# Shorter range over which Pool shares the weight-split subtraction with the Vector engine, with the Pool unit loop bounded separately

A Trainium2 kernel in raw Bass, reviewed for correctness before it was run.

## The reference

~~~python
import jax, jax.numpy as jnp
from jax import lax
import numpy as np
import math
D_MODEL = 1024
BATCH = 1
SEQ = 256
DEPTH = 1
CHUNK = 64
EXPAND = 2
E_A = EXPAND * D_MODEL // 2
E_B = EXPAND * D_MODEL // 2
A_GROUPS = 8
A_BLOCK = 128
B_GROUPS = 8
CONV_WIDTH = 31
PLE_DIM = 256
NORM_EPS = 1e-6
LN_EPS = 1e-5
N_IN = 3 * E_A + 3 * E_B + 2 * D_MODEL
SPLIT_IDX = [E_A, 2 * E_A, 3 * E_A, 3 * E_A + E_B, 3 * E_A + 2 * E_B,
             3 * E_A + 3 * E_B, 3 * E_A + 3 * E_B + D_MODEL]
def _rmsnorm(x, g):
    xf = x.astype(jnp.float32)
    y = xf * lax.rsqrt(jnp.mean(xf * xf, axis=-1, keepdims=True) + NORM_EPS)
    return (y * g.astype(jnp.float32)).astype(x.dtype)
def _normalize(x):
    xf = x.astype(jnp.float32)
    mu = jnp.mean(xf, axis=-1, keepdims=True)
    var = jnp.mean(jnp.square(xf - mu), axis=-1, keepdims=True)
    return (xf - mu) * lax.rsqrt(var + LN_EPS)
def _chunk_causal_mask():
    c = jnp.arange(A_BLOCK) // CHUNK
    return c[:, None] >= c[None, :]
def _spatial_gating_branch(u, v, z, ln_g, ln_b, ws, bs):
    b_, s_, _ = v.shape
    v = (_normalize(v) * ln_g.astype(jnp.float32) + ln_b.astype(jnp.float32)).astype(u.dtype)
    ws = jnp.where(_chunk_causal_mask()[None], ws, jnp.zeros_like(ws))
    vb = v.reshape(b_, s_ // A_BLOCK, A_BLOCK, A_GROUPS, E_A // A_GROUPS)
    mixed = jnp.einsum('gij,bnjgc->bnigc', ws, vb) + bs.T[:, :, None]
    mixed = mixed.reshape(b_, s_, E_A)
    return u * mixed * jax.nn.silu(z)
def _conformer_conv_branch(a, a_gate, z, conv_w, conv_b, gn_g, gn_b):
    h = a * jax.nn.sigmoid(a_gate)
    h = lax.conv_general_dilated(
        h, conv_w[:, None, :].astype(h.dtype), window_strides=(1,),
        padding=[(CONV_WIDTH - 1, 0)], dimension_numbers=('NWC', 'WIO', 'NWC'),
        feature_group_count=E_B) + conv_b
    b_, s_, _ = h.shape
    hn = _normalize(h.reshape(b_, s_, B_GROUPS, E_B // B_GROUPS)).reshape(b_, s_, E_B)
    hn = (hn * gn_g.astype(jnp.float32) + gn_b.astype(jnp.float32)).astype(a.dtype)
    return jax.nn.silu(hn) * jax.nn.silu(z)
def first_inputs(seed: int = 0) -> dict:
    key = jax.random.key(seed)
    ks = jax.random.split(key, 20)
    f32 = jnp.float32
    nrm = lambda k, shape, scale: jax.random.normal(k, shape, f32) * scale
    return {
        "x": nrm(ks[0], (BATCH, SEQ, D_MODEL), 1.0),
        "p": nrm(ks[1], (DEPTH, BATCH, SEQ, PLE_DIM), 1.0),
        "norm_g": 1.0 + nrm(ks[2], (DEPTH, D_MODEL), 0.05),
        "w_in": nrm(ks[3], (DEPTH, D_MODEL, N_IN), D_MODEL ** -0.5),
        "b_in": nrm(ks[4], (DEPTH, N_IN), 0.02),
        "a_ln_g": 1.0 + nrm(ks[5], (DEPTH, E_A), 0.05),
        "a_ln_b": nrm(ks[6], (DEPTH, E_A), 0.02),
        "a_ws": nrm(ks[7], (DEPTH, A_GROUPS, A_BLOCK, A_BLOCK), A_BLOCK ** -0.5),
        "a_bs": 1.0 + nrm(ks[8], (DEPTH, A_GROUPS, A_BLOCK), 0.1),
        "b_conv_w": nrm(ks[9], (DEPTH, CONV_WIDTH, E_B), CONV_WIDTH ** -0.5),
        "b_conv_b": nrm(ks[10], (DEPTH, E_B), 0.02),
        "b_gn_g": 1.0 + nrm(ks[11], (DEPTH, E_B), 0.05),
        "b_gn_b": nrm(ks[12], (DEPTH, E_B), 0.02),
        "w_pa": nrm(ks[13], (DEPTH, E_A, D_MODEL), E_A ** -0.5),
        "w_pb": nrm(ks[14], (DEPTH, E_B, D_MODEL), E_B ** -0.5),
        "w_out": nrm(ks[15], (DEPTH, D_MODEL, D_MODEL), D_MODEL ** -0.5),
        "ple_norm_g": 1.0 + nrm(ks[16], (DEPTH, D_MODEL), 0.05),
        "w_ple_gate": nrm(ks[17], (DEPTH, D_MODEL, D_MODEL), D_MODEL ** -0.5),
        "w_ple": nrm(ks[18], (DEPTH, PLE_DIM, D_MODEL), PLE_DIM ** -0.5),
        "final_g": 1.0 + nrm(ks[19], (D_MODEL,), 0.05),
    }
def first_block(x, p, norm_g, w_in, b_in, a_ln_g, a_ln_b, a_ws, a_bs, b_conv_w, b_conv_b,
              b_gn_g, b_gn_b, w_pa, w_pb, w_out, ple_norm_g, w_ple_gate, w_ple, final_g):
    for i in range(DEPTH):
        h = _rmsnorm(x, norm_g[i])
        proj = jnp.einsum('bsd,dn->bsn', h, w_in[i]) + b_in[i]
        u, v, za, ab, ab_gate, zb, g_a, g_b = jnp.split(proj, SPLIT_IDX, axis=-1)
        y_a = _spatial_gating_branch(jax.nn.gelu(u), jax.nn.gelu(v), za,
                                     a_ln_g[i], a_ln_b[i], a_ws[i], a_bs[i])
        y_b = _conformer_conv_branch(ab, ab_gate, zb, b_conv_w[i], b_conv_b[i],
                                     b_gn_g[i], b_gn_b[i])
        merged = (jax.nn.sigmoid(g_a) * jnp.einsum('bse,ed->bsd', y_a, w_pa[i])
                  + jax.nn.sigmoid(g_b) * jnp.einsum('bse,ed->bsd', y_b, w_pb[i]))
        x = x + jnp.einsum('bsd,de->bse', merged, w_out[i])
        ple_gate = jax.nn.sigmoid(jnp.einsum('bsd,de->bse', _rmsnorm(x, ple_norm_g[i]), w_ple_gate[i]))
        x = x + ple_gate * jnp.einsum('bsk,kd->bsd', p[i], w_ple[i])
    return _rmsnorm(x, final_g)
HEAD_DIM = 64
N_HEADS_A = 8
N_HEADS_B = 8
D_A = N_HEADS_A * HEAD_DIM
D_B = N_HEADS_B * HEAD_DIM
N_IDX_HEADS = 8
IDX_DIM = 64
D_RNN = 512
N_RNN_BLOCKS = 8
RNN_BLOCK = D_RNN // N_RNN_BLOCKS
CONV_WIDTH_2 = 4
LRU_C = 8.0
D_FF = 4 * D_MODEL
MOBA_BLOCK = 256
MOBA_TOPK = 3
DSA_MAX_TOPK = 256
Q_BLOCK = 128
N_BUCKETS = 32
MAX_DISTANCE = 128
N_BRANCHES = 3
N_ATTN_HEADS = N_HEADS_A + N_HEADS_B
EPS = 1e-6
NEG = -1e30
IN_SPLITS = (D_A, D_A, D_A,
             D_B, D_B, D_B,
             N_IDX_HEADS * IDX_DIM,
             IDX_DIM,
             N_IDX_HEADS,
             D_RNN, D_RNN,
             N_BRANCHES * D_MODEL)
D_IN = sum(IN_SPLITS)
IN_OFFSETS = tuple(int(o) for o in np.cumsum(IN_SPLITS)[:-1])
def rms_norm(x, g):
    xf = x.astype(jnp.float32)
    y = xf * lax.rsqrt(jnp.mean(xf * xf, axis=-1, keepdims=True) + EPS)
    return (y * g.astype(jnp.float32)).astype(x.dtype)
def t5_bucket(dist):
    n = jnp.maximum(dist, 0)
    max_exact = N_BUCKETS // 2
    nf = jnp.maximum(n, 1).astype(jnp.float32)
    large = max_exact + (jnp.log(nf / max_exact) / math.log(MAX_DISTANCE / max_exact)
                         * (N_BUCKETS - max_exact)).astype(jnp.int32)
    large = jnp.minimum(large, N_BUCKETS - 1)
    return jnp.where(n < max_exact, n, large)
def moba_attention(q, k, v, bias_tab):
    B, S, H, dh = q.shape
    nb = -(-S // MOBA_BLOCK)
    pad = nb * MOBA_BLOCK - S
    kp = jnp.pad(k, ((0, 0), (0, pad), (0, 0), (0, 0)))
    vp = jnp.pad(v, ((0, 0), (0, pad), (0, 0), (0, 0)))
    kblk = kp.reshape(B, nb, MOBA_BLOCK, H, dh).transpose(0, 3, 1, 2, 4)
    vblk = vp.reshape(B, nb, MOBA_BLOCK, H, dh).transpose(0, 3, 1, 2, 4)
    kmean = jnp.mean(kblk, axis=3)
    n_sel = min(MOBA_TOPK, nb)
    scale = dh ** -0.5
    b_ix = jnp.arange(B)[:, None, None, None]
    h_ix = jnp.arange(H)[None, None, :, None]
    blk_ids = jnp.arange(nb)
    bias_t = bias_tab.T
    def one_block(qb):
        t0 = qb * Q_BLOCK
        cur = t0 // MOBA_BLOCK
        t = t0 + jnp.arange(Q_BLOCK)
        qq = lax.dynamic_slice_in_dim(q, t0, Q_BLOCK, axis=1)
        gate = jnp.einsum('bqhd,bhnd->bqhn', qq, kmean).astype(jnp.float32)
        gate = jnp.where(blk_ids < cur, gate, NEG)
        _, sel = lax.top_k(gate, n_sel)
        sel_ok = sel < cur
        kg = kblk[b_ix, h_ix, sel]
        vg = vblk[b_ix, h_ix, sel]
        s_past = jnp.einsum('bqhd,bqhnkd->bqhnk', qq, kg).astype(jnp.float32) * scale
        pos_past = sel[..., None] * MOBA_BLOCK + jnp.arange(MOBA_BLOCK)
        bias_past = bias_t[h_ix[..., None], t5_bucket(t[None, :, None, None, None] - pos_past)]
        s_past = jnp.where(sel_ok[..., None], s_past + bias_past, NEG)
        k_own = lax.dynamic_slice_in_dim(kp, cur * MOBA_BLOCK, MOBA_BLOCK, axis=1)
        v_own = lax.dynamic_slice_in_dim(vp, cur * MOBA_BLOCK, MOBA_BLOCK, axis=1)
        rel = t[:, None] - (cur * MOBA_BLOCK + jnp.arange(MOBA_BLOCK))[None, :]
        bias_own = bias_tab[t5_bucket(rel)].transpose(0, 2, 1)[None]
        s_own = jnp.einsum('bqhd,bkhd->bqhk', qq, k_own).astype(jnp.float32) * scale + bias_own
        s_own = jnp.where((rel >= 0)[None, :, None, :], s_own, NEG)
        logits = jnp.concatenate([s_past.reshape(B, Q_BLOCK, H, n_sel * MOBA_BLOCK), s_own], axis=-1)
        p = jax.nn.softmax(logits, axis=-1).astype(v.dtype)
        p_past = p[..., :n_sel * MOBA_BLOCK].reshape(B, Q_BLOCK, H, n_sel, MOBA_BLOCK)
        p_own = p[..., n_sel * MOBA_BLOCK:]
        return (jnp.einsum('bqhnk,bqhnkd->bqhd', p_past, vg)
                + jnp.einsum('bqhk,bkhd->bqhd', p_own, v_own))
    out = lax.map(one_block, jnp.arange(S // Q_BLOCK))
    return out.transpose(1, 0, 2, 3, 4).reshape(B, S, H * dh)
def dsa_attention(q, k, v, qi, ki, wi, bias_tab):
    B, S, H, dh = q.shape
    n_keep = min(DSA_MAX_TOPK, S // 4)
    scale = dh ** -0.5
    idx_scale = (N_IDX_HEADS ** -0.5) * (IDX_DIM ** -0.5)
    s_all = jnp.arange(S)
    def one_block(qb):
        t0 = qb * Q_BLOCK
        t = t0 + jnp.arange(Q_BLOCK)
        qq = lax.dynamic_slice_in_dim(q, t0, Q_BLOCK, axis=1)
        qiq = lax.dynamic_slice_in_dim(qi, t0, Q_BLOCK, axis=1)
        wq = lax.dynamic_slice_in_dim(wi, t0, Q_BLOCK, axis=1)
        dots = jnp.einsum('bqhd,bsd->bqhs', qiq, ki)
        score = jnp.einsum('bqh,bqhs->bqs', wq, jax.nn.relu(dots)).astype(jnp.float32) * idx_scale
        score = jnp.where((s_all[None, :] <= t[:, None])[None], score, NEG)
        _, idx = lax.top_k(score, n_keep)
        ok = idx <= t[None, :, None]
        kg = jax.vmap(lambda kk, ii: kk[ii])(k, idx)
        vg = jax.vmap(lambda vv, ii: vv[ii])(v, idx)
        bias = bias_tab[t5_bucket(t[None, :, None] - idx)].transpose(0, 1, 3, 2)
        logits = jnp.einsum('bqhd,bqkhd->bqhk', qq, kg).astype(jnp.float32) * scale + bias
        logits = jnp.where(ok[:, :, None, :], logits, NEG)
        p = jax.nn.softmax(logits, axis=-1).astype(v.dtype)
        return jnp.einsum('bqhk,bqkhd->bqhd', p, vg)
    out = lax.map(one_block, jnp.arange(S // Q_BLOCK))
    return out.transpose(1, 0, 2, 3, 4).reshape(B, S, H * dh)
def causal_depthwise_conv(x, w, b):
    S = x.shape[1]
    xp = jnp.pad(x, ((0, 0), (CONV_WIDTH_2 - 1, 0), (0, 0)))
    y = b
    for i in range(CONV_WIDTH_2):
        y = y + w[i] * xp[:, i:i + S]
    return y
def rg_lru(x, w_r, b_r, w_i, b_i, lam):
    B, S, C = x.shape
    xb = x.reshape(B, S, N_RNN_BLOCKS, RNN_BLOCK)
    r = jax.nn.sigmoid(jnp.einsum('bsnc,ncd->bsnd', xb, w_r).reshape(B, S, C) + b_r)
    i = jax.nn.sigmoid(jnp.einsum('bsnc,ncd->bsnd', xb, w_i).reshape(B, S, C) + b_i)
    log_a = -LRU_C * r.astype(jnp.float32) * jax.nn.softplus(-lam.astype(jnp.float32))
    a = jnp.exp(log_a)
    u = jnp.sqrt(-jnp.expm1(2.0 * log_a)) * (i * x).astype(jnp.float32)
    def combine(left, right):
        a1, b1 = left
        a2, b2 = right
        return a1 * a2, a2 * b1 + b2
    _, h = lax.associative_scan(combine, (a, u), axis=1)
    return h.astype(x.dtype)
def token_mixer(xn, w_in, conv_w, conv_b, w_r, b_r, w_i, b_i, lam, w_pa, w_pb, w_pc, w_o, rel_bias):
    B, S, _ = xn.shape
    proj = xn @ w_in
    (qa, ka, va, qb, kb, vb, qi, ki, wi, xc, yc, gates) = jnp.split(proj, IN_OFFSETS, axis=-1)
    heads_a = lambda z: z.reshape(B, S, N_HEADS_A, HEAD_DIM)
    heads_b = lambda z: z.reshape(B, S, N_HEADS_B, HEAD_DIM)
    y_a = moba_attention(heads_a(qa), heads_a(ka), heads_a(va), rel_bias[:, :N_HEADS_A])
    y_b = dsa_attention(heads_b(qb), heads_b(kb), heads_b(vb),
                        qi.reshape(B, S, N_IDX_HEADS, IDX_DIM), ki, wi, rel_bias[:, N_HEADS_A:])
    y_c = rg_lru(causal_depthwise_conv(xc, conv_w, conv_b), w_r, b_r, w_i, b_i, lam) * jax.nn.gelu(yc)
    g = jax.nn.sigmoid(gates).reshape(B, S, N_BRANCHES, D_MODEL)
    merged = g[:, :, 0] * (y_a @ w_pa) + g[:, :, 1] * (y_b @ w_pb) + g[:, :, 2] * (y_c @ w_pc)
    return merged @ w_o
def squared_relu_mlp(xn, w_up, w_down):
    return jnp.square(jax.nn.relu(xn @ w_up)) @ w_down
def second_inputs(seed: int = 0) -> dict:
    key = jax.random.key(seed)
    ks = jax.random.split(key, 20)
    f32 = jnp.float32
    nrm = lambda k, shape, s: jax.random.normal(k, shape, f32) * s
    u = jax.random.uniform(ks[10], (DEPTH, D_RNN), f32, minval=0.9, maxval=0.999)
    a = u ** (1.0 / LRU_C)
    lam = jnp.log(a) - jnp.log1p(-a)
    return {
        "x": nrm(ks[0], (BATCH, SEQ, D_MODEL), 1.0),
        "rel_bias": nrm(ks[1], (N_BUCKETS, N_ATTN_HEADS), 0.5),
        "norm_mix_g": 1.0 + nrm(ks[2], (DEPTH, D_MODEL), 0.05),
        "w_in": nrm(ks[3], (DEPTH, D_MODEL, D_IN), D_MODEL ** -0.5),
        "conv_w": nrm(ks[4], (DEPTH, CONV_WIDTH_2, D_RNN), CONV_WIDTH_2 ** -0.5),
        "conv_b": nrm(ks[5], (DEPTH, D_RNN), 0.02),
        "w_r": nrm(ks[6], (DEPTH, N_RNN_BLOCKS, RNN_BLOCK, RNN_BLOCK), RNN_BLOCK ** -0.5),
        "b_r": nrm(ks[7], (DEPTH, D_RNN), 0.1),
        "w_i": nrm(ks[8], (DEPTH, N_RNN_BLOCKS, RNN_BLOCK, RNN_BLOCK), RNN_BLOCK ** -0.5),
        "b_i": nrm(ks[9], (DEPTH, D_RNN), 0.1),
        "lru_lambda": lam,
        "w_pa": nrm(ks[11], (DEPTH, D_A, D_MODEL), D_A ** -0.5),
        "w_pb": nrm(ks[12], (DEPTH, D_B, D_MODEL), D_B ** -0.5),
        "w_pc": nrm(ks[13], (DEPTH, D_RNN, D_MODEL), D_RNN ** -0.5),
        "w_o": nrm(ks[14], (DEPTH, D_MODEL, D_MODEL), D_MODEL ** -0.5),
        "norm_mlp_g": 1.0 + nrm(ks[15], (DEPTH, D_MODEL), 0.05),
        "w_up": nrm(ks[16], (DEPTH, D_MODEL, D_FF), D_MODEL ** -0.5),
        "w_down": nrm(ks[17], (DEPTH, D_FF, D_MODEL), D_FF ** -0.5),
        "final_norm_g": 1.0 + nrm(ks[18], (D_MODEL,), 0.05),
    }
def second_block(x, rel_bias, norm_mix_g, w_in, conv_w, conv_b, w_r, b_r, w_i, b_i, lru_lambda,
              w_pa, w_pb, w_pc, w_o, norm_mlp_g, w_up, w_down, final_norm_g):
    for l in range(DEPTH):
        x = x + token_mixer(rms_norm(x, norm_mix_g[l]), w_in[l], conv_w[l], conv_b[l],
                            w_r[l], b_r[l], w_i[l], b_i[l], lru_lambda[l],
                            w_pa[l], w_pb[l], w_pc[l], w_o[l], rel_bias)
        x = x + squared_relu_mlp(rms_norm(x, norm_mlp_g[l]), w_up[l], w_down[l])
    return rms_norm(x, final_norm_g)
def setup_inputs(seed=0):
    out = dict(first_inputs(seed))
    for name, value in second_inputs(seed + 1).items():
        if name != "x":
            out[name + "_2"] = value
    return out
def reference(
    x, p, norm_g, w_in, b_in, a_ln_g, a_ln_b, a_ws, a_bs, b_conv_w, b_conv_b, b_gn_g, b_gn_b,
    w_pa, w_pb, w_out, ple_norm_g, w_ple_gate, w_ple, final_g, rel_bias_2, norm_mix_g_2, w_in_2,
    conv_w_2, conv_b_2, w_r_2, b_r_2, w_i_2, b_i_2, lru_lambda_2, w_pa_2, w_pb_2, w_pc_2, w_o_2,
    norm_mlp_g_2, w_up_2, w_down_2, final_norm_g_2,
):
    x = first_block(
        x, p, norm_g, w_in, b_in, a_ln_g, a_ln_b, a_ws, a_bs, b_conv_w, b_conv_b, b_gn_g,
        b_gn_b, w_pa, w_pb, w_out, ple_norm_g, w_ple_gate, w_ple, final_g,
    )
    return second_block(
        x, rel_bias_2, norm_mix_g_2, w_in_2, conv_w_2, conv_b_2, w_r_2, b_r_2, w_i_2, b_i_2,
        lru_lambda_2, w_pa_2, w_pb_2, w_pc_2, w_o_2, norm_mlp_g_2, w_up_2, w_down_2,
        final_norm_g_2,
    )
_drawn_inputs = setup_inputs
def setup_inputs(seed=0):
    import zlib
    import numpy as np
    out = dict(_drawn_inputs(seed))
    spreads = {}
    factors = {'b_in': 3.315,
     'a_ln_g': 3.936,
     'a_ln_b': 6.404,
     'b_conv_b': 4.24,
     'b_gn_g': 3.392,
     'b_gn_b': 6.577,
     'ple_norm_g': 9.977,
     'b_r_2': 8.0,
     'b_i_2': 7.289,
     'a_bs': 2.895}
    for name, (base, spread) in spreads.items():
        noise = np.random.default_rng([zlib.crc32(name.encode()), seed]).standard_normal(out[name].shape)
        drawn = base * np.exp(spread * noise) if base else spread * noise
        out[name] = __import__('jax').numpy.asarray(drawn.astype(out[name].dtype))
    for name, factor in factors.items():
        out[name] = (out[name] * factor).astype(out[name].dtype)
    return out
~~~

## The kernel before

This version passed the check below.

Parts that the change does not touch are left out, as marked.

~~~python
import numpy as np
import concourse.bass as bass
from concourse import mybir
from contextlib import ExitStack
F32 = mybir.dt.float32
F32R = mybir.dt.float32r
ALU = mybir.AluOpType
ACT = mybir.ActivationFunctionType
P = 128
S = 256
D = 1024
KD = D // P
NR = S // P
TAPS = 31
PAD = TAPS - 1
TAPS2 = 4
DH = 64
HEADS = 8
KEEP = 64
NT = 4
FF = 4096
BW = 384
COPIES = P // (2 * HEADS)
NEG = -1e30
TAKEN = -3e38
EPS = 1e-6
LN_EPS = 1e-5
IDX_SCALE = (HEADS ** -0.5) * (DH ** -0.5)
UW = 2048
SLOTS = 3
LRU_C = 8.0
C_BIN, C_NORM, C_CONVB, C_GNG, C_GNB, C_PLE, C_FIN, C_MIX = 0, 64, 72, 80, 88, 96, 104, 112
D_MLP, D_CW2, D_CB2, D_BR, D_BI, D_LAM, D_LNG, D_LNB = 0, 8, 24, 28, 32, 36, 40, 48
def plan_units():
    units = []
    for j in range(4):
        units += [("ab", j), ("ag", j)]
    for kind, n in (("v", 4), ("u", 4), ("za", 4), ("zb", 4), ("ga", 4), ("gb", 4), ("pa", 4), ("pb", 4),
                    ("ple", 1), ("out", 4), ("ple2", 1), ("gate", 4), ("qi", 2), ("ki", 1), ("xc", 2),
                    ("yc", 2), ("kb", 2), ("qb", 2), ("vb", 2), ("qa", 2), ("ka", 2), ("va", 2),
                    ("g2", 12), ("pc2", 2), ("pb2", 2), ("pa2", 2), ("wo", 4), ("up", 1)):
        units += [(kind, j) for j in range(n)]
    for j in range(15):
        units += [("up", j + 1), ("down", j)]
    return units + [("down", 15)]
UNITS = plan_units()
FIRST = {}
for _c, (_kind, _j) in enumerate(UNITS):
    if _j == 0:
        FIRST[_kind] = _c
ACT_DRAINS = ("ab", "ag", "v", "u", "za", "zb", "ga", "gb", "up")
DVE_DRAINS = ("pa", "pb", "out", "gate", "qi", "ki", "xc", "yc", "kb", "qb", "vb", "qa", "ka", "va", "g2",
              "pc2", "pb2", "pa2", "wo")
TAPS_A_STEP = 9
GN_AT = 22
POOL_WORDS = 1024
SHARED_END = 64
IDX_AT = 54
TOP_AT = 58
LRU_AT = 58
HEAD_AT = 64
ALONE_FROM, ALONE_END = 3, FIRST["gb"]
UP0 = FIRST["up"]
LOOP0 = UP0 + 1
LOOP_PAIRS = 15
PAIRS_A_TURN = 3
def shared(c):
    return c < SHARED_END and UNITS[c][0] not in ("ki", "ple", "ple2")
def pool_alone(c):
    return ALONE_FROM <= c < ALONE_END
def pool_count(c):
    return sum(shared(b) * (1 + pool_alone(b)) for b in range(c + 1))
def lo_count(c):
    return sum(not pool_alone(b) for b in range(c + 1))
def drained_count(c):
    kinds = ACT_DRAINS if UNITS[c][0] in ACT_DRAINS else DVE_DRAINS
    return sum(k in kinds for k, _ in UNITS[:c + 1])
def block_program(nc, I, onehot, causal, scratch, out):
    ctx = ExitStack()
    with ctx:
        def sb(name, shape, dt=F32):
            return ctx.enter_context(nc.sbuf_tensor("s_" + name, shape, dt))
        def sem(name):
            return ctx.enter_context(nc.semaphore(name))
        raw = sb("raw", [P, SLOTS, UW])
        whi = sb("whi", [P, SLOTS, UW], F32R)
        wlo = sb("wlo", [P, SLOTS, UW], F32R)
        a_hi, a_lo = sb("a_hi", [P, KD, S], F32R), sb("a_lo", [P, KD, S], F32R)
        b_hi, b_lo = sb("b_hi", [P, KD, S], F32R), sb("b_lo", [P, KD, S], F32R)
        c_hi, c_lo = sb("c_hi", [P, NT, S], F32R), sb("c_lo", [P, NT, S], F32R)
        xT = sb("xT", [P, KD, S])
        abc = sb("abc", [P, 3 * UW])
        x_rows = abc[:, 0:UW].rearrange("p (r n) -> p r n", r=NR)
        v_rows = x_rows
        mix = abc[:, 0:UW].rearrange("p (t s) -> p t s", t=KD)
        gate_a = mix
        xn = abc[:, UW:2 * UW].rearrange("p (t s) -> p t s", t=KD)
        u_act = abc[:, UW:2 * UW].rearrange("p (t s) -> p t s", t=KD)
        gate_b = u_act
        conv = abc[:, 2 * UW:3 * UW].rearrange("p (t s) -> p t s", t=KD)
        sq1 = conv
        gates2 = abc[:, :].rearrange("p (t s) -> p t s", t=3 * KD)
        xcc = abc[:, 0:1024].rearrange("p (t s) -> p t s", t=NT)
        lru_r = abc[:, 1024:2048].rearrange("p (t s) -> p t s", t=NT)
        lru_i = abc[:, 2048:3072].rearrange("p (t s) -> p t s", t=NT)
        lru_a = abc[:, 3072:4096].rearrange("p (t s) -> p t s", t=NT)
        lru_b = abc[:, 4096:5120].rearrange("p (t s) -> p t s", t=NT)
        y_rows = abc[:, 0:UW].rearrange("p (r n) -> p r n", r=NR)
        y_sq = abc[:, UW:UW + D]
        reg_d = sb("reg_d", [P, KD * (S + PAD)])
        h_pad = reg_d[:, :].rearrange("p (t s) -> p t s", t=KD)
        sq2 = reg_d[:, 0:UW].rearrange("p (t s) -> p t s", t=KD)
        qi = reg_d[:, 0:1024].rearrange("p (t s) -> p t s", t=NT)
        ki = reg_d[:, 1024:1280]
        score = reg_d[:, 1280:1664]
        keep = reg_d[:, 1664:2048]
        z = [reg_d[:, 0:384], reg_d[:, 384:768]]
        reg_e = sb("reg_e", [P, UW])
        ws_rows = reg_e[:, 0:1024].rearrange("p (g j) -> p g j", g=KD)
        z_b = reg_e[:, :].rearrange("p (t s) -> p t s", t=KD)
        w_gates = reg_e[:, 0:1024].rearrange("p (w t m) -> p w t m", w=2, t=NT)
        causal_sb = reg_e[:, 1024:1408]
        onehot_sb = reg_e[0:32, 1408:1792]
        relb_sb = reg_e[0:32, 1792:1808]
        heads_sb = reg_e[0:32, 1808:1808 + P]
        qa = reg_e[:, 0:1024].rearrange("p (t s) -> p t s", t=NT)
        ka = reg_e[:, 1024:2048].rearrange("p (t s) -> p t s", t=NT)
        x4_rows = reg_e[:, :].rearrange("p (r n) -> p r n", r=NR)
        reg_f = sb("reg_f", [P, UW])
        bias_v = reg_f[0:1, 0:1024]
        p_rows = reg_f[:, 1024:1536].rearrange("p (r k) -> p r k", r=NR)
        merged = reg_f[:, :].rearrange("p (t s) -> p t s", t=KD)
        qb = reg_f[:, 0:1024].rearrange("p (t s) -> p t s", t=NT)
        kb = reg_f[:, 1024:2048].rearrange("p (t s) -> p t s", t=NT)
        relu_t = [reg_f[:, 0:384], reg_f[:, 384:768]]
        reg_w = sb("reg_w", [P, UW])
        wsT = reg_w[:, 0:1024].rearrange("p (g i) -> p g i", g=KD)
        gn_sq = reg_w[:, 0:1024].rearrange("p (t s) -> p t s", t=NT)
        bs_bc = reg_w[:, 1024:2048].rearrange("p (g i) -> p g i", g=KD)
        va = reg_w[:, 0:1024].rearrange("p (r n) -> p r n", r=NR)
        vb = reg_w[:, 1024:2048].rearrange("p (r n) -> p r n", r=NR)
        fin_bc = reg_w[:, 0:1024]
        tmp = sb("tmp", [P, 3, 2 * S])
        vec_rows = tmp[:, 0, :].rearrange("p (a b) -> p a b", a=4)
        reg_s = sb("reg_s", [P, 3476])
        yc = reg_s[:, 0:1024].rearrange("p (t s) -> p t s", t=NT)
        xc = reg_s[:, 1024:2060].rearrange("p (t s) -> p t s", t=NT)
        pT = [reg_s[:, 1024:1408], reg_s[:, 1408:1792]]
        bias_t = reg_s[:, 2060:3084].rearrange("p (b h s) -> p b h s", b=2, h=2)
        rv_sb = reg_s[:, 2060:2444]
        bkm = [reg_s[:, 3084:3468], reg_d[:, 768:1152]]
        ident = sb("ident", [P, P])
        ones = sb("ones", [P, P])
        o128 = sb("o128", [P, P])
        o1024 = sb("o1024", [P, P])
        sel_var = sb("sel_var", [P, NT, NT])
        sel_bc = sb("sel_bc", [NT, NT, P])
        vec = sb("vec", [P, 120])
        w_conv = sb("w_conv", [P, TAPS * KD])
        vec2 = sb("vec2", [P, 56])
        fm = sb("fm", [P, KD])
        r_bc = sb("r_bc", [P, S])
        r8_bc = sb("r8_bc", [P, S])
        r2_bc = sb("r2_bc", [P, S])
        r3_bc = sb("r3_bc", [P, S])
        r_col = sb("r_col", [P, NR])
        wi = sb("wi", [P, NR, HEADS])
        top8 = sb("top8", [P, NR, HEADS])
        ssq = sb("ssq", [P, NR])
        rinv = sb("rinv", [P, NR])
        rstd = sb("rstd", [P, NR])
        diag = tmp[:, 1, 0:S].rearrange("p (r n) -> p r n", r=NR)
        table_probe = sb("table_probe", [1, 1])
        bn = sb("bn", [P, NR, 4, 6])
        mv = sb("mv", [P, NR, 2])
        gs, gr = r2_bc[0:NT, :], r8_bc[0:NT, :]
        sp = sb("sp", [P, 8, NT])
        mx = sb("mx", [P, 16, NR])
        nmx = sb("nmx", [P, 16, NR])
        rs = sb("rs", [P, 16, NR])
        rr = sb("rr", [P, 16, NR])
        U = [ctx.enter_context(nc.psum_tensor(f"unit{i}", [P, 512], F32)) for i in range(SLOTS)]
        M = [ctx.enter_context(nc.psum_tensor(f"misc{i}", [P, 512], F32)) for i in range(5)]
        names = """loaded0 loaded1 loaded2 ki_loaded x_loaded0 x_loaded1 vec_loaded vec2_loaded early_loaded
            late_loaded consts hi_ready lo_ready multiplied act_drained dve_drained vchain achain
            ssq_ready rinv_ready rstd_ready diag_ready rbc_ready xn_ready vecs_T vecs_ready in_hi
            in_lo xT_raw xT_raw_ready pT_ready pT_hi pT_lo wsT_ready wsT_sb rowsum_mm bs_ready
            h_ready tap conv_mean d_ready gsq_ready gvar_ready gstd_ready grcp_ready gbc_ready
            hn_ready silu_ready yb_ready stats_v vvar_ready vstd_ready vn_ready mixed y_a ya_hi
            ya_lo yb_hi yb_lo mg_hi mg_lo x1_hi x1_lo sq_ready ms_ready r1_std gate_sig x2_ready
            b2_hi b2_lo sq12 ms2_ready s2_std s3_pre s3_std rb_ready rcol_T rcol_ready gfree dots
            relu_done sc_step bias_rows_T rv_ready heads_ready sq_summed y_mm pool_lo_ready scratch_stored
            bias_loaded0 bias_loaded1 xcc_ready ri_ready ri_act lru_act lru_dve yc_act g_act
            km_ready bkm_ready s_mm z_ready exp_done p_ready t_mm pT_copied pv_mm o_hi o_lo yc_hi
            yc_lo m2_hi m2_lo x4_hi x4_lo x4T x4_copied r4_ssq r4_ready sq_up h_hi h_lo fin_y
            fin_ssq fin_inv fin_std fin_out stored bias_reloaded0 bias_reloaded1 mg_added km_step
            mx_ready x3_ready u_gated mix_ready lam_abs lam_exp lam_ready""".split()
        sems = {n: sem(n) for n in names}
        loaded = [sems["loaded0"], sems["loaded1"], sems["loaded2"]]
        bias_loaded = [sems["bias_loaded0"], sems["bias_loaded1"]]
        bias_reloaded = [sems["bias_reloaded0"], sems["bias_reloaded1"]]
        Sm = sems
        block = ctx.enter_context(nc.Block())
        def unit_words(c):
            kind = UNITS[c][0]
            return {"ple": 1024, "ple2": 1024}.get(kind, UW)
        def ring_view(ring, c):
            kind = UNITS[c][0]
            if kind == "ki":
                return ring[:, c % SLOTS, :].rearrange("p (k n) -> p k n", k=KD)[:, :, 0:136]
            return ring[:, c % SLOTS, 0:unit_words(c)]
        off1 = {"u": 0, "v": 1024, "za": 2048, "ab": 3072, "ag": 4096, "zb": 5120, "ga": 6144, "gb": 7168}
        off2 = {"qa": 0, "ka": 512, "va": 1024, "qb": 1536, "kb": 2048, "vb": 2560, "qi": 3072, "ki": 3584,
                "wi": 3648, "xc": 3656, "yc": 4168, "g2": 4680}
        w1 = I["w_in"][0].rearrange("(k p) n -> p k n", p=P)
        w2 = I["w_in_2"][0].rearrange("(k p) n -> p k n", p=P)
        def unit_source(c):
            kind, j = UNITS[c]
            if kind in off1:
                return w1[:, :, off1[kind] + S * j:off1[kind] + S * (j + 1)]
            if kind in off2:
                return w2[:, :, off2[kind] + S * j:off2[kind] + S * (j + 1)]
            if kind in ("ple", "ple2"):
                h = 512 * (kind == "ple2")
                return I["w_ple"][0].rearrange("(k p) n -> p k n", p=P)[:, :, h:h + 512]
            if kind in ("pa2", "pb2", "pc2"):
                w = I["w_" + kind[:2] + "_2"][0].rearrange("(k p) n -> p k n", p=P)
                return w[:, :, 512 * j:512 * (j + 1)]
            w = I[{"pa": "w_pa", "pb": "w_pb", "out": "w_out", "gate": "w_ple_gate", "wo": "w_o_2",
                   "up": "w_up_2"}[kind]][0].rearrange("(k p) n -> p k n", p=P)
            return w[:, :, S * j:S * (j + 1)]
        w_up = I["w_up_2"][0].rearrange("(k p) n -> p k n", p=P)
        w_down = I["w_down_2"][0].rearrange("(j k p) n -> p j k n", p=P, k=2)
        def slot3(ring, slot, k):
            return ring[:, slot, :].rearrange("p (k n) -> p k n", k=k)
        def load_bias(eng, pair):
            head0 = HEADS + 2 * pair if pair < 4 else 2 * (pair - 4)
            src = bass.AP(tensor=scratch.tensor, offset=head0 * P * BW + P - 1,
                          ap=[[BW - 1, P], [P * BW, 2], [1, S]])
            done = bias_loaded[pair] if pair < 2 else bias_reloaded[pair % 2]
            eng.dma_start(bias_t[:, pair % 2, :, :], src).then_inc(done, 16)
        def wait_bias(eng, pair):
            if pair < 2:
                eng.wait_ge(bias_loaded[pair], 16)
            else:
                eng.wait_ge(bias_reloaded[pair % 2], 16 * (pair // 2))
        def rows(name):
            return I[name].rearrange("a (t p) -> (a t) p", p=P) if len(I[name].shape) == 2 else \
                I[name].rearrange("(t p) -> t p", p=P)
        vector_loads = [(0, C_BIN, rows("b_in")), (0, C_NORM, rows("norm_g")), (0, C_CONVB, rows("b_conv_b")),
                 (0, C_GNG, rows("b_gn_g")), (0, C_GNB, rows("b_gn_b")), (0, C_PLE, rows("ple_norm_g")),
                 (0, C_FIN, rows("final_g")), (0, C_MIX, rows("norm_mix_g_2"))]
        cw = I["b_conv_w"][0].rearrange("k (t p) -> (k t) p", p=P)
        vector_loads += [(1, 0, cw[0:P]), (2, 0, cw[P:TAPS * KD])]
        vector_loads += [(3, D_MLP, rows("norm_mlp_g_2")),
                  (3, D_CW2, I["conv_w_2"][0].rearrange("k (t p) -> (k t) p", p=P)),
                  (3, D_CB2, rows("conv_b_2")), (3, D_BR, rows("b_r_2")), (3, D_BI, rows("b_i_2")),
                  (3, D_LAM, rows("lru_lambda_2")), (3, D_LNG, rows("a_ln_g")), (3, D_LNB, rows("a_ln_b"))]
        @block.sync
        def _(sy):
            for r in range(NR):
                sy.dma_start(x_rows[:, r, :], I["x"][0].rearrange("(r p) d -> r p d", p=P)[r]
                             ).then_inc(Sm[f"x_loaded{r}"], 16)
            def load(c):
                if c >= SLOTS:
                    sy.wait_ge(Sm["lo_ready"], lo_count(c - SLOTS))
                    if shared(c - SLOTS):
                        sy.wait_ge(Sm["pool_lo_ready"], pool_count(c - SLOTS))
                kind, j = UNITS[c]
                k = {"ple": 2, "ple2": 2, "pa2": 4, "pb2": 4, "pc2": 4}.get(kind, KD)
                if kind == "ki":
                    dst = slot3(raw, c % SLOTS, KD)
                    for half in range(2):
                        sy.dma_start(dst[:, :, 64 * half:64 * half + 64],
                                     w2[:, :, off2["ki"]:off2["ki"] + 64]).then_inc(Sm["ki_loaded"], 16)
                    sy.dma_start(dst[:, :, 128:136],
                                 w2[:, :, off2["wi"]:off2["wi"] + 8]).then_inc(loaded[c % SLOTS], 16)
                    return
                dst = raw[:, c % SLOTS, 0:unit_words(c)].rearrange("p (k n) -> p k n", k=k)
                sy.dma_start(dst, unit_source(c)).then_inc(loaded[c % SLOTS], 16)
            for c in range(LOOP0):
                load(c)
                if c == 0:
                    for tile, r0, src in vector_loads:
                        sy.dma_start(vec_rows[r0:r0 + src.shape[0], tile, :], src
                                     ).then_inc(Sm["vec2_loaded" if tile else "vec_loaded"], 16)
                if c == 1:
                    sy.dma_start(ws_rows, I["a_ws"][0].rearrange("g i j -> i g j")).then_inc(Sm["early_loaded"], 16)
                    sy.dma_start(bs_bc, I["a_bs"][0].partition_broadcast(P)).then_inc(Sm["early_loaded"], 16)
                    sy.dma_start(bias_v, I["b_in"][:, 1024:2048]).then_inc(Sm["early_loaded"], 16)
                    sy.dma_start(p_rows, I["p"][0, 0].rearrange("(r p) k -> p r k", p=P)
                                 ).then_inc(Sm["early_loaded"], 16)
                if c == FIRST["pb"] + 1:
                    sy.wait_ge(Sm["yb_ready"], 4)
                    sy.dma_start(causal_sb, causal).then_inc(Sm["late_loaded"], 16)
                    sy.dma_start(onehot_sb, onehot).then_inc(Sm["late_loaded"], 16)
                    sy.dma_start(relb_sb, I["rel_bias_2"]).then_inc(Sm["late_loaded"], 16)
                    sy.wait_ge(Sm["gfree"], 1)
                    for w, name in enumerate(("w_r_2", "w_i_2")):
                        for half in range(2):
                            sy.dma_start(w_gates[64 * half:64 * half + 64, w, :, 64 * half:64 * half + 64],
                                         I[name][0].rearrange("(t h) c d -> h c t d", h=2)[half]
                                         ).then_inc(Sm["late_loaded"], 16)
                if c == FIRST["wo"]:
                    sy.wait_ge(Sm["pv_mm"], 2 * HEADS)
                    sy.dma_start(fin_bc, I["final_norm_g_2"].partition_broadcast(P)).then_inc(Sm["late_loaded"], 16)
                if c == FIRST["gate"]:
                    sy.wait_ge(Sm["rv_ready"], 2)
                    sy.dma_start(scratch, rv_sb.rearrange("p (a u) -> p a u", a=1).to_broadcast([P, P // COPIES, BW])
                                 ).then_inc(Sm["scratch_stored"], 16)
                    sy.wait_ge(Sm["scratch_stored"], 16)
                if c == FIRST["gate"] + 1:
                    load_bias(sy, 0)
                    load_bias(sy, 1)
            with sy.Fori(0, LOOP_PAIRS // PAIRS_A_TURN) as i:
                for q in range(PAIRS_A_TURN):
                    for half in range(2):
                        c = LOOP0 + 2 * q + half
                        sy.wait_ge(Sm["lo_ready"], 6 * i + lo_count(c - SLOTS))
                        if half == 0:
                            src = w_up[:, :, bass.ds(S * PAIRS_A_TURN * i + S * (q + 1), S)]
                            dst = slot3(raw, c % SLOTS, KD)
                        else:
                            src = w_down[:, bass.ds(PAIRS_A_TURN * i + q, 1), :, :].rearrange("p a k n -> p (a k) n")
                            dst = slot3(raw, c % SLOTS, 2)
                        sy.dma_start(dst, src).then_inc(loaded[c % SLOTS], 16)
            c = LOOP0 + 2 * LOOP_PAIRS
            sy.wait_ge(Sm["lo_ready"], lo_count(c - SLOTS))
            sy.dma_start(slot3(raw, c % SLOTS, 2), w_down[:, FF // S - 1, :, :]).then_inc(loaded[c % SLOTS], 16)
            for n in range(2 * NR):
                r, cols = n // 2, slice(512 * (n % 2), 512 * (n % 2) + 512)
                sy.wait_ge(Sm["fin_out"], n + 1)
                sy.dma_start(out[0].rearrange("(r p) d -> r p d", p=P)[r][:, cols], y_rows[:, r, cols]
                             ).then_inc(Sm["stored"], 16)
            sy.wait_ge(Sm["stored"], 16 * 2 * NR)
        @block.gpsimd
        def _(gp):
            for t, val in ((ident, 0.0), (ones, 1.0), (o128, 1.0 / P), (o1024, 1.0 / D)):
                gp.memset(t[:, :], val).then_inc(Sm["consts"], 1)
            gp.memset(sel_var[:, :, :], 0.0).then_inc(Sm["consts"], 1)
            gp.memset(sel_bc[:, :, :], 0.0).then_inc(Sm["consts"], 1)
            gp.wait_ge(Sm["consts"], 6)
            gp.affine_select(out=ident[:, :], in_=ident[:, :], compare_op=ALU.not_equal, fill=1.0, base=0,
                             pattern=[[-1, P]], channel_multiplier=1).then_inc(Sm["consts"], 1)
            gp.affine_select(out=sel_var[:, :, :], in_=sel_var[:, :, :], compare_op=ALU.not_equal, fill=1.0 / P,
                             base=0, pattern=[[1, NT], [-1, NT]], channel_multiplier=0).then_inc(Sm["consts"], 1)
            gp.affine_select(out=sel_bc[:, :, :], in_=sel_bc[:, :, :], compare_op=ALU.not_equal, fill=1.0, base=0,
                             pattern=[[-1, NT], [0, P]], channel_multiplier=1).then_inc(Sm["consts"], 1)
            gp.memset(h_pad[:, :, 0:PAD], 0.0).then_inc(Sm["h_ready"], 1)
            for c in range(SHARED_END):
                if c == FIRST["pa"] + 4:
                    gp.wait_ge(Sm["yb_ready"], 4)
                    gp.memset(w_gates, 0.0).then_inc(Sm["gfree"], 1)
                if shared(c):
                    gp.wait_ge(Sm["hi_ready"], c + 1)
                    for w0 in (0, POOL_WORDS) if pool_alone(c) else (POOL_WORDS,):
                        cols = slice(w0, w0 + POOL_WORDS)
                        gp.tensor_tensor(wlo[:, c % SLOTS, cols], raw[:, c % SLOTS, cols],
                                         whi[:, c % SLOTS, cols].bitcast(F32), ALU.subtract
                                         ).then_inc(Sm["pool_lo_ready"], 1)
                if FIRST["out"] + 2 < c <= FIRST["out"] + 5:
                    n = c - FIRST["out"] - 2
                    gp.wait_ge(Sm["sq_ready"], n + 1)
                    if n > 1:
                        gp.wait_ge(Sm["sq_summed"], n - 1)
                    gp.tensor_tensor(sq1[:, 0:2, :], sq1[:, 0:2, :], sq1[:, 2 * n:2 * n + 2, :], ALU.add
                                     ).then_inc(Sm["sq_summed"], 1)
                if c < 2:
                    continue
                kind, j = UNITS[c - 2]
                if kind == "ag":
                    gp.wait_ge(Sm["act_drained"], c - 1)
                    a, g = (2 * j) % 3, (2 * j + 1) % 3
                    gp.tensor_tensor(h_pad[:, 2 * j:2 * j + 2, PAD:PAD + S],
                                     tmp[:, a, :].rearrange("p (t s) -> p t s", t=2),
                                     tmp[:, g, :].rearrange("p (t s) -> p t s", t=2), ALU.mult
                                     ).then_inc(Sm["h_ready"], 1)
                elif kind == "za":
                    gp.wait_ge(Sm["act_drained"], c - 1)
                    gp.tensor_tensor(u_act[:, 2 * j:2 * j + 2, :], u_act[:, 2 * j:2 * j + 2, :],
                                     tmp[:, (8 + j) % 3, :].rearrange("p (t s) -> p t s", t=2), ALU.mult
                                     ).then_inc(Sm["u_gated"], 1)
            gp.wait_ge(Sm["km_ready"], 2)
            for h in range(HEADS):
                wait_bias(gp, h // 2)
                if h >= 2:
                    gp.wait_ge(Sm["z_ready"], h - 1)
                bt = bias_t[:, (h // 2) % 2, h % 2, :]
                gp.tensor_tensor(bkm[h % 2][:, 0:S], bt, keep[:, 0:S], ALU.add).then_inc(Sm["bkm_ready"], 1)
                gp.tensor_tensor(bkm[h % 2][:, S:S + P], bt[:, P:S], keep[:, S:S + P], ALU.add
                                 ).then_inc(Sm["bkm_ready"], 1)
                if h % 2:
                    pair = h // 2 + 2
                    gp.wait_ge(Sm["bkm_ready"], 2 * (h + 1))
                    load_bias(gp, pair)
            for pair in range(6, 8):
                gp.wait_ge(Sm["z_ready"], 2 * (pair - 1))
                load_bias(gp, pair)
        @block.scalar
        def _(act):
            chain = [0]
            def link(ins):
                chain[0] += 1
                ins.then_inc(Sm["achain"], 1)
                act.wait_ge(Sm["achain"], chain[0])
            act.wait_ge(Sm["consts"], 9)
            act.activation(table_probe[:, :], ones[0:1, 0:1], ACT.Sqrt)
            def hi(c):
                act.wait_ge(loaded[c % SLOTS], 16 * (c // SLOTS + 1))
                if UNITS[c][0] == "ki":
                    act.wait_ge(Sm["ki_loaded"], 32)
                if c >= SLOTS:
                    act.wait_ge(Sm["multiplied"], c - SLOTS + 1)
                act.activation(ring_view(whi, c), ring_view(raw, c), ACT.Copy).then_inc(Sm["hi_ready"], 1)
            for r in range(NR):
                act.wait_ge(Sm[f"x_loaded{r}"], 16)
                act.activation(abc[:, 2 * UW + D * r:2 * UW + D * (r + 1)], x_rows[:, r, :], ACT.Square,
                               accum_out=ssq[:, r:r + 1]).then_inc(Sm["ssq_ready"], 1)
            act.wait_ge(Sm["rinv_ready"], 1)
            act.activation(rstd[:, :], rinv[:, :], ACT.Sqrt).then_inc(Sm["rstd_ready"], 1)
            hi(0)
            for k in range(KD):
                act.wait_ge(Sm["xn_ready"], k + 1)
                act.activation(a_hi[:, k, :], xn[:, k, :], ACT.Copy).then_inc(Sm["in_hi"], 1)
            hi(1)
            def drain_tiles(c, dst, func, col):
                act.wait_ge(Sm["multiplied"], c + 1)
                for n in range(2):
                    ins = act.activation(dst(n), U[c % SLOTS][:, S * n:S * n + S], func,
                                         bias=vec[:, col + n:col + n + 1])
                ins.then_inc(Sm["act_drained"], 1)
            def tmp_tile(slot):
                return lambda n: tmp[:, slot, S * n:S * n + S]
            tmp_use = [0]
            def take_tmp():
                n = tmp_use[0]
                tmp_use[0] += 1
                if 3 <= n < 11:
                    act.wait_ge(Sm["h_ready"], (n - 3) // 2 + 2)
                elif n >= 11:
                    act.wait_ge(Sm["u_gated"], n - 10)
                return n % 3
            def gn_square(b):
                act.wait_ge(Sm["d_ready"], 2 * (b + 1))
                act.activation(gn_sq, conv[:, 4 * b:4 * b + 4, :], ACT.Square).then_inc(Sm["gsq_ready"], 1)
            def gn_std(b):
                act.wait_ge(Sm["gvar_ready"], b + 1)
                act.activation(gs, M[2][0:NT, 0:S], ACT.Sqrt, bias=LN_EPS).then_inc(Sm["gstd_ready"], 1)
            def gn_silu(b):
                act.wait_ge(Sm["hn_ready"], 2 * (b + 1))
                for t in range(4 * b, 4 * b + 4):
                    act.activation(conv[:, t, :], conv[:, t, :], ACT.Silu, bias=vec[:, C_GNB + t:C_GNB + t + 1],
                                   scale=vec[:, C_GNG + t:C_GNG + t + 1]).then_inc(Sm["silu_ready"], 1)
            for c in range(1, FIRST["pa"] + 1):
                kind, j = UNITS[c - 1]
                col = C_BIN + off1[kind] // P + 2 * j
                hi(c + 1)
                if c == 1:
                    act.wait_ge(Sm["vecs_ready"], 4)
                if kind == "ab":
                    drain_tiles(c - 1, tmp_tile(take_tmp()), ACT.Identity, col)
                elif kind == "ag":
                    drain_tiles(c - 1, tmp_tile(take_tmp()), ACT.Sigmoid, col)
                elif kind == "v":
                    act.wait_ge(Sm["multiplied"], c)
                    if j == 0:
                        act.wait_ge(Sm["xT_raw"], 4)
                    act.activation(v_rows[:, :, S * j:S * j + S],
                                   U[(c - 1) % SLOTS][:, :].rearrange("p (r s) -> p r s", r=NR),
                                   ACT.Gelu_apprx_tanh).then_inc(Sm["act_drained"], 1)
                elif kind == "u":
                    drain_tiles(c - 1, lambda n, j=j: u_act[:, 2 * j + n, :], ACT.Gelu_apprx_tanh, col)
                elif kind == "za":
                    drain_tiles(c - 1, tmp_tile(take_tmp()), ACT.Silu, col)
                elif kind == "zb":
                    if j == 0:
                        act.wait_ge(Sm["wsT_ready"], 2)
                    drain_tiles(c - 1, lambda n, j=j: z_b[:, 2 * j + n, :], ACT.Silu, col)
                elif kind == "ga":
                    act.wait_ge(Sm["ya_lo"], j + 1)
                    drain_tiles(c - 1, lambda n, j=j: gate_a[:, 2 * j + n, :], ACT.Sigmoid, col)
                elif kind == "gb":
                    act.wait_ge(Sm["y_a"], j + 1)
                    drain_tiles(c - 1, lambda n, j=j: gate_b[:, 2 * j + n, :], ACT.Sigmoid, col)
                if c == 2:
                    act.wait_ge(Sm["pT_ready"], 1)
                    act.activation(c_hi[:, 0:2, :], M[4][:, :].rearrange("p (k s) -> p k s", k=2), ACT.Copy
                                   ).then_inc(Sm["pT_hi"], 1)
                if c == 7:
                    for h in range(2):
                        act.wait_ge(Sm["wsT_ready"], h + 1)
                        ins = act.activation(wsT[:, 4 * h:4 * h + 4, :],
                                             M[h][:, :].rearrange("p (g i) -> p g i", g=4), ACT.Copy)
                        ins.then_inc(Sm["wsT_sb"], 1)
                if c == FIRST["u"] + 1:
                    act.wait_ge(Sm["vvar_ready"], 1)
                    act.activation(rstd[:, :], rinv[:, :], ACT.Sqrt).then_inc(Sm["vstd_ready"], 1)
                if kind == "zb":
                    act.wait_ge(Sm["y_a"], j + 1)
                    act.activation(b_hi[:, 2 * j:2 * j + 2, :], mix[:, 2 * j:2 * j + 2, :], ACT.Copy
                                   ).then_inc(Sm["ya_hi"], 1)
                if c == GN_AT + 1:
                    gn_square(0)
                if c == GN_AT + 2:
                    gn_std(0)
# ... lines 506 to 536 left out
            act.activation(sp[:, 1, :], sp[:, 0, :], ACT.Exp, scale=-1.0).then_inc(Sm["lam_exp"], 1)
            hi(FIRST["gate"] + 1)
            act.wait_ge(Sm["ms_ready"], 1)
            act.activation(r3_bc[:, :], M[4][:, 0:S], ACT.Sqrt, bias=EPS).then_inc(Sm["r1_std"], 1)
            for j in range(4):
                c = FIRST["gate"] + j
                act.wait_ge(Sm["dve_drained"], drained_count(c))
                act.activation(tmp[:, j % 3, :], tmp[:, j % 3, :], ACT.Sigmoid).then_inc(Sm["gate_sig"], 1)
# ... lines 545 to 689 left out
        def _(ve):
# ... lines 691 to 916 left out
            ve.tensor_scalar(sp[:, 7, :], sp[:, 6, :], -LRU_C, None, ALU.mult).then_inc(Sm["lam_ready"], 1)
            lo(FIRST["gate"] + 1)
            ve.wait_ge(Sm["r1_std"], 1)
            link(ve.reciprocal(r_bc[:, :], r3_bc[:, :]))
            for j in range(4):
                c = FIRST["gate"] + j
                bc = r_bc[:, :].rearrange("p (a s) -> p a s", a=1).to_broadcast([P, 2, S])
                ve.wait_ge(Sm["multiplied"], c + 1)
# ... lines 925 to 1210 left out
        def _(pe):
# ... lines 1212 to 1398 left out
            def mean_square():
# ... lines 1400 to 1403 left out
                ins.then_inc(Sm["ms_ready"], 1)
            arriving([FIRST["gate"]], a_hi, a_lo, arrival("x1_hi", "x1_lo"), between=mean_square)
            for j in range(1, 4):
                columns(FIRST["gate"] + j, a_hi, a_lo)
            pe.wait_ge(Sm["r1_std"], 1)
            for j in range(4):
# ... lines 1410 to 1570 left out
_INS = ["x", "p", "norm_g", "w_in", "b_in", "a_ln_g", "a_ln_b", "a_ws", "a_bs", "b_conv_w", "b_conv_b", "b_gn_g",
# ... lines 1572 to 1585 left out
def kernel(**inputs):
# ... lines 1587 to 1592 left out
    aps = {n: nc.dram_tensor(n, a.shape, mybir.dt.from_np(a.dtype), kind="ExternalInput").ap()
           for n, a in arrays.items()}
    scratch = nc.dram_tensor("bias_by_distance", [P, P // COPIES, BW], F32).ap()
    out = nc.dram_tensor("out", [1, S, D], F32, kind="ExternalOutput").ap()
# ... lines 1597 to 1600 left out
~~~

## The change

Each weight unit is split into a high part, copied by ScalarE, and a low residual `raw - whi`. Pool takes all of that residual for units 3 to 27 and half of it for units 0 to 2 and for most of units 28 to 63. The change ends Pool's part at unit 28, where its solo range also ends, so VectorE computes the whole residual from there on and, in this subtraction, no longer contends with Pool for the shared SBUF ports. The Pool loop had used `SHARED_END` as its bound, so it now runs to `FIRST["gate"] + 1` and still reaches its other duties.

~~~diff
--- before.py
+++ after.py
@@ -53,9 +53,9 @@
               "pc2", "pb2", "pa2", "wo")
 TAPS_A_STEP = 9
 GN_AT = 22
 POOL_WORDS = 1024
-SHARED_END = 64
+SHARED_END = 28
 IDX_AT = 54
 TOP_AT = 58
 LRU_AT = 58
 HEAD_AT = 64
@@ -346,9 +346,9 @@
                              base=0, pattern=[[1, NT], [-1, NT]], channel_multiplier=0).then_inc(Sm["consts"], 1)
             gp.affine_select(out=sel_bc[:, :, :], in_=sel_bc[:, :, :], compare_op=ALU.not_equal, fill=1.0, base=0,
                              pattern=[[-1, NT], [0, P]], channel_multiplier=1).then_inc(Sm["consts"], 1)
             gp.memset(h_pad[:, :, 0:PAD], 0.0).then_inc(Sm["h_ready"], 1)
-            for c in range(SHARED_END):
+            for c in range(FIRST["gate"] + 1):
                 if c == FIRST["pa"] + 4:
                     gp.wait_ge(Sm["yb_ready"], 4)
                     gp.memset(w_gates, 0.0).then_inc(Sm["gfree"], 1)
                 if shared(c):
~~~

## The check

The check is the build for the chip, then a run in the instruction-level simulator with its race detector on. The run must end, and the outputs must be finite and agree with the reference within bounds. The ways it can end:

A. it passes
B. a data race: two accesses to the same memory (SBUF, PSUM or DRAM) that nothing orders, a PSUM bank conflict among them
C. a semaphore race: a wait that different increments can meet, or an increment or clear that is not ordered with a wait and can change what the wait sees
D. deadlock or hang: instructions wait on each other for ever, whether the build finds the cycle, the simulator stops, or the run times out
E. NaN or inf turns up in an output or on the way
F. wrong values: finite, but they differ from the reference by more than the check allows
G. a read of memory that was never written or still holds another tile's data, or an access out of bounds
H. the build refuses the kernel: no space, an operand or instruction that the hardware rules do not allow, or a check of the builder such as low-precision accumulation
I. the chip stops the program with an error

## The review, before the run

**Unit numbers.** ab/ag are 0-7, v 8, u 12, za 16, zb 20, ga 24, gb 28, pa 32, pb 36, ple 40, out 41-44, ple2 45, gate 46-49, qi 50, ki 52, qa 63-64. So `ALONE_END` is 28. With `SHARED_END = 28`, `shared` holds for units 0-27 and `pool_alone` for 3-27.

**Pool's other work in the loop.** The `w_gates` memset is at c = 36. The square sums need `FIRST["out"] + 2 < c <= FIRST["out"] + 5`, so c = 44, 45, 46 with n = 1, 2, 3. `range(FIRST["gate"] + 1)` ends at 46, so the third sum is kept. Leaving the bound at `SHARED_END` would have dropped `gfree` and `sq_summed` and hung the kernel. The `ag` and `za` products end at c = 21.

**Counts.** `lo_count` depends only on `pool_alone`, which is unchanged, so every `lo_ready` wait keeps its number, including `6 * i + lo_count(c - SLOTS)` in the loop. `pool_count` stops at 3 + 2·25 = 53, and Pool increments `pool_lo_ready` exactly 53 times. Sync waits on it only under `shared(c - SLOTS)`, last for load 30 at `pool_count(27)` = 53.

**Residual ring.** For c >= 28, except `ple`, `ple2` and `ki`, VectorE must write all 2048 words. Its `lo` is not shown, but it already ran unshared for units from 64 up, with the same 2048-word width. Units 28-63 should take that path.

The second half of `wlo` in the slot of unit 28 was written by Pool for unit 25. PE reads unit 25 before `multiplied` reaches 26. `act.wait_ge(Sm["multiplied"], c - SLOTS + 1)` precedes `hi_ready` for 28, which should precede VectorE's write. The first half already relied on this chain.

Reload of `raw` is safe: `lo_ready` covers the only remaining residual reader, and ScalarE's copy precedes it.

**Lost pacing of Pool.** This is the real risk. Pool no longer waits on `hi_ready` after unit 27, so its later writes can come sooner.

- **`w_gates` memset.** It writes `reg_e[:, 0:1024]`, where `z_b` tiles 0-3 live. It used to follow `hi_ready` 36; now only `gp.wait_ge(Sm["yb_ready"], 4)` remains. That is enough if the y_b product only reads `z_b` and lands elsewhere, as the in-place Silu on `conv` suggests. If the product were stored in `z_b`, the later hi/lo copies could race. Sync uses the same wait before it overwrites `reg_e[:, 1024:1408]`, which supports the first reading. Sync fills `w_gates` only after `gfree`.
- **`sq1` sums.** They wait for `sq_ready` n + 1, and for `sq_summed` n - 1 when n > 1. Operands are complete and Pool-to-Pool order is explicit. Pool has fewer waits here, so no new cycle appears.
- **`bkm` writes.** They used to follow `hi_ready` 64; now they follow `km_ready` 2 and `wait_bias`. `bkm[1]` is `reg_d[:, 768:1152]`, over the ends of `qi` and `ki`. The keep mask needs every index score, hence every dot product that reads those tiles. `bkm[0]`, at `reg_s[:, 3084:3468]`, overlaps no other named view. Reuse from h = 2 is held by `z_ready` h - 1.
- **`bias_t` reloads.** They wait for `bkm_ready` or `z_ready`; scratch is ordered through `bias_loaded`, which sync issues after `scratch_stored`.

**Engine rules and numerics.** The subtraction is the same fp32 operation with an F32R result. Pool touches no PSUM. By the Trainium skill's SBUF page, Pool and a Vector instruction with two SBUF inputs contend for a shared port, which affects time only. No tile shape or allocation changes, and no region loses its writer.

**Least trust.** The early `w_gates` memset against users of `z_b`, because the y_b code is not shown. A second use of `SHARED_END` in the hidden parts is a smaller doubt.

Chances: A 0.89, B 0.05, C 0.01, D 0.02, E 0.005, F 0.01, G 0.005, H 0.005, I 0.005.

Forecast: A

## The result

The version passed the check. It also gave the right result on a Trainium2 chip.

## An earlier try

An earlier version of this change deadlocked:

~~~text
DeadlockException: Deadlock detected!
simulate(): machine quiescent with 9 timeline(s) still parked — deadlock:
  core 0 I-218: parked on SemWait { wait: SyncWait { sync_type: semaphore, id: 112, ant_name: Some("lo_ready"), wait_mode: sem_ge_imm, wait_value: Some(24), wait_reg: None }, receive_overhead_ns: 0 }
  core 0 I-2242: parked on SemWait { wait: SyncWait { sync_type: semaphore, id: 165, ant_name: Some("r1_std"), wait_mode: sem_ge_imm, wait_value: Some(1), wait_reg: None }, receive_overhead_ns: 7 }
  core 0 I-2244: parked on DeviceAcquire { device: Engine { engine: DVE, component: WAIT_STAGE }, role: OTHER, parts: DeviceParts { mask: 65535, mode: 0 } }
  core 0 I-503: parked on SemWait { wait: SyncWait { sync_type: semaphore, id: 198, ant_name: Some("km_ready"), wait_mode: sem_ge_imm, wait_value: Some(2), wait_reg: None }, receive_overhead_ns: 8 }
  core 0 I-5534: parked on SemWait { wait: SyncWait { sync_type: semaphore, id: 185, ant_name: Some("sq_summed"), wait_mode: sem_ge_imm, wait_value: Some(3), wait_reg: None }, receive_overhead_ns: 12 }
[cut]
~~~

From that version to this one:

~~~diff
--- before.py
+++ after.py
@@ -341,19 +341,19 @@
             gp.memset(sel_bc[:, :, :], 0.0).then_inc(Sm["consts"], 1)
             gp.wait_ge(Sm["consts"], 6)
             gp.affine_select(out=ident[:, :], in_=ident[:, :], compare_op=ALU.not_equal, fill=1.0, base=0,
                              pattern=[[-1, P]], channel_multiplier=1).then_inc(Sm["consts"], 1)
             gp.affine_select(out=sel_var[:, :, :], in_=sel_var[:, :, :], compare_op=ALU.not_equal, fill=1.0 / P,
                              base=0, pattern=[[1, NT], [-1, NT]], channel_multiplier=0).then_inc(Sm["consts"], 1)
             gp.affine_select(out=sel_bc[:, :, :], in_=sel_bc[:, :, :], compare_op=ALU.not_equal, fill=1.0, base=0,
                              pattern=[[-1, NT], [0, P]], channel_multiplier=1).then_inc(Sm["consts"], 1)
             gp.memset(h_pad[:, :, 0:PAD], 0.0).then_inc(Sm["h_ready"], 1)
-            for c in range(FIRST["gate"]):
+            for c in range(FIRST["gate"] + 1):
                 if c == FIRST["pa"] + 4:
                     gp.wait_ge(Sm["yb_ready"], 4)
                     gp.memset(w_gates, 0.0).then_inc(Sm["gfree"], 1)
                 if shared(c):
                     gp.wait_ge(Sm["hi_ready"], c + 1)
                     for w0 in (0, POOL_WORDS) if pool_alone(c) else (POOL_WORDS,):
                         cols = slice(w0, w0 + POOL_WORDS)
                         gp.tensor_tensor(wlo[:, c % SLOTS, cols], raw[:, c % SLOTS, cols],
                                          whi[:, c % SLOTS, cols].bitcast(F32), ALU.subtract
~~~

## Which parts matter

Each of these was run through the same check:

- the change without its part at lines 57 to 57 (from `SHARED_END = 64`) of the kernel before: deadlocked ("DeadlockException: Deadlock detected! / simulate(): machine quiescent with 18 timeline(s) still parked — deadlock: /   core 0 I-2327: parked on SemWait { wait: SyncWait { sync_type: semaphore, id: 113, ant_name: Some("multiplied"), wait_mode: sem_ge_imm, wait_value: Some(48), wait_reg: None }, receive_overhead_ns: 7 }")
- the change without its part at lines 350 to 350 (from `for c in range(SHARED_END):`) of the kernel before: deadlocked ("DeadlockException: Deadlock detected! / simulate(): machine quiescent with 6 timeline(s) still parked — deadlock: /   core 0 I-182: parked on SemWait { wait: SyncWait { sync_type: semaphore, id: 178, ant_name: Some("gfree"), wait_mode: sem_ge_imm, wait_value: Some(1), wait_reg: None }, receive_overhead_ns: 0 }")

## Why

The change edits one number that had two jobs. `SHARED_END` decides which units Pool helps to split, through `shared`, and it had also been the trip count of Pool's unit loop. The runs show that both edits are needed and that the new bound has no trip to spare.

**The loop bound.** Two duties sit in late trips. The memset of `w_gates` runs at `c == FIRST["pa"] + 4`, which is trip 36. The square sums run under `FIRST["out"] + 2 < c <= FIRST["out"] + 5`, which is trips 44, 45 and 46, since `out` starts at 41. `FIRST["gate"]` is 46, so `range(FIRST["gate"] + 1)` ends exactly on the last sum.

With `for c in range(SHARED_END):` kept and `SHARED_END = 28`, Pool leaves after trip 27 and never raises `gfree`. Sync stands at `sy.wait_ge(Sm["gfree"], 1)` right after it issues load 37. The run parked on `gfree` at value 1.

The earlier try used `range(FIRST["gate"])`, which ends at trip 45. Two sums ran and `sq_summed` stopped at 2. The run shows a wait for 3.

The third increment belongs before Pool's `gp.wait_ge(Sm["km_ready"], 2)` in code order, but it was never emitted, so Pool went on to that wait. The other waits fit a chain from there:
- `mean_square` in the PE block raises `ms_ready`, and its omitted lines presumably hold the `sq_summed` wait.
- ScalarE waits for `ms_ready` before the `Sqrt` that raises `r1_std`.
- VectorE waits for `r1_std` right after `lo(FIRST["gate"] + 1)`, its work on unit 47.
- `lo_count(48)` is 24, the value that load 51 in sync wants. It stays short if unit 48 is split after the `r1_std` wait.

At the root is a missing increment, not a cycle.

**The sharing limit.** With the new loop bound but `SHARED_END = 64`, units 47 to 63 (except `ki`) still count as shared while Pool stops at 46. Pool's increments end at `pool_count(46)` = 47 - 2 + 25 = 70, and `pool_count(47)` asks for 71. The run parked on `multiplied` at 48, the value that unit 47 produces. The PE wait that ties this to `pool_lo_ready` is in omitted lines, so that link is inferred.

**Counts in the passing version.** `lo_count` depends only on `pool_alone`, which did not change, so the loop waits `6 * i + lo_count(c - SLOTS)` hold. Pool raises `pool_lo_ready` 28 + 25 = 53 times. Sync's last wait on it is for load 30, at `pool_count(27)` = 53. `SHARED_END = 28` equals `ALONE_END = FIRST["gb"]`. A value of 27 would leave unit 27 marked Pool-alone yet not shared, and no shown code would split it; not run.

**Lost pacing.** Pool no longer waits for `hi_ready` after unit 27. The memset is held by `gp.wait_ge(Sm["yb_ready"], 4)`. The sums are held by `gp.wait_ge(Sm["sq_ready"], n + 1)` and by `sq_summed`. The `bkm` writes are held by `km_ready`, `wait_bias` and `z_ready`. The race detector found nothing in the passing run, so these waits are enough in that run.

**Not settled.** The bodies of `lo`, `mean_square` and the y_b product are left out, so their side of the ordering is known only from the pass. No timing is given, so nothing shows that the kernel became faster.

## On a chip

The simulator pass leaves open whether taking Pool off these units saves time; the Trainium skill's page on SBUF says that a Vector instruction with two SBUF inputs and a Pool instruction that reads SBUF contend for a shared port, but no timing is shown. As to correctness, the version also gave the right result on a Trainium2 chip.

## The review in hindsight

The forecast was right. The deciding step was listing Pool's other work by trip: "so c = 44, 45, 46 with n = 1, 2, 3. `range(FIRST["gate"] + 1)` ends at 46, so the third sum is kept." The earlier try, one trip shorter, deadlocked on exactly that sum. The sentence that the old bound "would have dropped `gfree` and `sq_summed` and hung the kernel" was borne out by the run without the loop edit, which parked on `gfree`.

The review did not work out the opposite split, the new bound with `SHARED_END` at 64, where 70 increments meet a demand for 71. It was not needed for the forecast.

One detail is wrong: `reg_d[:, 768:1152]` was said to lie "over the ends of `qi` and `ki`". It covers the end of `qi` (0 to 1024) and the start of `ki` (1024 to 1280). The ordering argument does not change.

The place given least trust, the earlier `w_gates` memset, showed no race.

## What to carry to other kernels

When a constant is lowered, find every job it does: here it was both a predicate on units and the trip count of a loop that carried unrelated work. For each such loop, list every conditional body with the trips on which it fires, and check the last of them against the new bound, because one lost trip can lose an increment and park its waiter for good. Then check the other direction, that every unit a shared predicate still promises is visited by the loop that must serve it.
